# A change to a kernel

A Trainium2 kernel in raw Bass. Each change is traced through the code before it is run; then its result is given, and at the end why.

## The inputs

From the reference program:

~~~python
D_MODEL = 1024
BATCH = 1
SEQ = 256
DEPTH = 2
N_EVEN = (DEPTH + 1) // 2
N_ODD = DEPTH // 2
A_WIDTH = D_MODEL // 2
A_HEADS = 4
A_HEAD_DIM = A_WIDTH // A_HEADS
MLSTM_CHUNK = 128
CONV_WIDTH = 5
B_WIDTH = D_MODEL - A_WIDTH
B_GROUPS = 4
B_GROUP_DIM = B_WIDTH // B_GROUPS
SGU_CHUNK = 128
AB_IN = 4 * A_WIDTH + 4 * A_HEADS + 2 * B_WIDTH
C_HEADS = 16
C_NOPE = 64
C_ROPE = 32
C_V = 64
Q_LORA = 384
KV_LORA = 256
C_IN = Q_LORA + KV_LORA + C_ROPE
ROPE_BASE = 10000.0
Q_BLOCK = 128
D_FF = 4 * D_MODEL
EPS = 1e-6
DEPTH_2 = 1
N_HEADS = 16
HEAD_DIM = D_MODEL // N_HEADS
N_MIXERS = 2
CHUNK = 64
LEFT_CHUNKS = 8
BAND = (LEFT_CHUNKS + 1) * CHUNK
REL_CLIP = 128
N_REL = (CHUNK - 1) + REL_CLIP + 1
D_FF_2 = int(math.ceil(D_MODEL * 8 / 3 / 256) * 256)
N_A_LAYERS = (DEPTH_2 + N_MIXERS - 1) // N_MIXERS
RMS_EPS = 1e-6
_drawn_inputs = setup_inputs
def setup_inputs(seed=0):
    out = dict(first_inputs(seed))
    for name, value in second_inputs(seed + 1).items():
        if name != "x":
            out[name + "_2"] = value
    return out
def setup_inputs(seed=0):
    import zlib
    import numpy as np
    out = dict(_drawn_inputs(seed))
    spreads = {}
    factors = {'ab_norm': 2.903,
     'ab_head_g': 7.141,
     'ab_v_g': 7.022,
     'ab_bs': 7.614,
     'c_norm': 8.0,
     'c_q_g': 8.0,
     'c_kv_g': 8.0,
     'g_pre_mix_2': 3.263,
     'g_post_mix_2': 3.514,
     'g_pre_ffn_2': 3.67,
     'g_post_ffn_2': 4.847}
    for name, (base, spread) in spreads.items():
        noise = np.random.default_rng([zlib.crc32(name.encode()), seed]).standard_normal(out[name].shape)
        drawn = base * np.exp(spread * noise) if base else spread * noise
        out[name] = __import__('jax').numpy.asarray(drawn.astype(out[name].dtype))
    for name, factor in factors.items():
        out[name] = (out[name] * factor).astype(out[name].dtype)
    return out
~~~

## The kernel

This version passes the check below. Parts that the changes do not touch are left out, as marked.

~~~python
import math
from contextlib import ExitStack
import concourse.bass as bass
import numpy as np
from concourse import mybir
F32 = mybir.dt.float32
F32R = mybir.dt.float32r
I32 = mybir.dt.int32
ALU = mybir.AluOpType
ACT = mybir.ActivationFunctionType
AX = mybir.AxisListType
P = 128
D = 1024
KB = D // P
S = 256
TB = S // P
PIECE = 2048
# ... lines 18 to 22 left out
B_W, B_G = 512, 4
C_H, C_NOPE, C_ROPE, C_V = 16, 64, 32, 64
C_QK = C_NOPE + C_ROPE
HALF = C_ROPE // 2
# ... lines 27 to 39 left out
P_QK, P_VA, P_VB, P_U, P_OA, P_AOUT = 0, 4, 6, 8, 10, 12
# ... lines 41 to 44 left out
P_COUT = P_UKV + 2
# ... lines 46 to 49 left out
P_GLU = P_O2 + 4
PIECES = P_GLU + 3 * GC
QK_ORDER = (0, 2, 1, 3)
T_AB, T_AMIX, T_FFN0, T_C, T_LAT, T_CMIX, T_FFN1, T_2, T_2MIX, T_GLU = range(10)
# ... lines 54 to 62 left out
VEC = {"ab_norm": 0, "ab_head_g": 8, "ab_bs": 12, "c_norm": 16, "c_q_g": 24, "c_kv_g": 27,
# ... lines 64 to 80 left out
PAIRS = {t: (2, 3, 0, 1) if t == T_AMIX else tuple(range(T_BANKS[t])) for t in range(len(T_BANKS))}
# ... lines 82 to 87 left out
def build(nc, d, out):
    ctx = ExitStack()
    with ctx:
# ... lines 91 to 95 left out
        raw = sb("raw", [P, RING, PIECE])
        w_hi = sb("w_hi", [P, RING, PIECE], F32R)
        w_lo = sb("w_lo", [P, RING, PIECE], F32R)
# ... lines 99 to 101 left out
        h_hi, h_lo = h_both[:, :, 0, :], h_both[:, :, 1, :]
# ... lines 103 to 162 left out
        ws_raw = g_act[:, 2, :].rearrange("p (g t) -> p g t", g=B_G)
# ... lines 164 to 217 left out
        first_half = sem("first_half")
        arrived = [sem(f"arrived{i}") for i in range(RING)]
        hi_ready = sem("hi_ready")
        lo_ready = sem("lo_ready")
        hi_half = sem("hi_half")
        lo_half = sem("lo_half")
        piece_used = sem("piece_used")
        x_loaded = [sem(f"x_loaded{tb}") for tb in range(TB)]
        norm_loaded = sem("norm_loaded")
        vecs_loaded = sem("vecs_loaded")
        ws_loaded = sem("ws_loaded")
# ... lines 229 to 255 left out
        h_hi_ready = sem("h_hi_ready")
# ... lines 257 to 323 left out
        def rows_of(w, k0, k1):
            return w.rearrange("(k p) n -> p k n", p=P)[:, k0:k1, :]
        def cols_of(w, k0, k1, c0, c1):
            return w.rearrange("(k p) n -> p k n", p=P)[:, k0:k1, c0:c1]
        ab_w, c_w, qkv = d["ab_w_in"][0], d["c_w_in"][0], d["w_qkv_2"][0]
        SRC = {}
        for j in range(4):
            SRC[P_QK + j] = cols_of(ab_w, 0, KB, QK_ORDER[j] * CH, (QK_ORDER[j] + 1) * CH)
        for first, c0 in ((P_VA, 1024), (P_OA, 1536), (P_U, w_uv0), (P_VB, w_uv0 + B_W)):
            for j in range(2):
                half = 1 - j if first == P_OA else j
                SRC[first + j] = cols_of(ab_w, 4 * half, 4 * half + 4, c0, c0 + 512)
        for first, w in ((P_AOUT, d["ab_w_out"][0]), (P_COUT, d["c_w_out"][0]), (P_O2, d["w_o_2"][0])):
            for j in range(4):
                rows = PAIRS[T_AMIX][j] if first == P_AOUT else j
                SRC[first + j] = rows_of(w, 2 * rows, 2 * rows + 2)
        for j, (k0, k1) in enumerate(((0, 3), (3, 6), (6, 8))):
            SRC[P_CIN + j] = rows_of(c_w, k0, k1)
        for j in range(2):
            SRC[P_UKV + j] = cols_of(d["c_w_ukv"][0], 0, 2, j * 1024, (j + 1) * 1024)
        for j in range(3):
            SRC[P_UQ + j] = cols_of(d["c_w_uq"][0], 0, 3, j * 512, (j + 1) * 512)
        for j in range(8):
            c0 = (j % 2) * D + (j // 2) * CH
            SRC[P_QK2 + j] = cols_of(qkv, 0, KB, c0, c0 + CH)
        for n in range(2):
            for j in range(2):
                SRC[P_V2 + 2 * n + j] = cols_of(qkv, 4 * j, 4 * j + 4, 2 * D + n * 512, 2 * D + (n + 1) * 512)
        def width(n):
            if n in SRC:
                return SRC[n].shape[1] * SRC[n].shape[2]
            return PIECE
# ... lines 356 to 367 left out
        def t_base(t):
            return sum(T_BANKS[:t])
# ... lines 370 to 375 left out
        def bank(b, n=1):
            return psum[:, b:b + n, :].rearrange("p b c -> p (b c)")
# ... lines 378 to 383 left out
        def col(name, i):
            c = VEC[name] + i
            return cols[:, c:c + 1]
        def gain(t, k):
            if t == T_AB:
                return col("ab_norm", k)
# ... lines 390 to 404 left out
        def load_vec(engine, name):
            r0, v = VEC[name], d[name]
            if name == "ab_conv":
                v = v[0].rearrange("w (k p) -> (w k) p", p=P)
            elif name == "ab_bs":
                v = v[0]
            elif name == "final_norm":
                v = v.rearrange("(k p) -> k p", p=P)
            else:
                v = v.rearrange("l (k p) -> (l k) p", p=P)
            return engine.dma_start(vecs[r0:r0 + v.shape[0], :], v)
        block = ctx.enter_context(nc.Block())
        @block.sync
        def _(sp):
            def load(n, slot, src, wide=PIECE, a=None):
                if not (isinstance(n, int) and n < RING):
                    sp.wait_ge(lo_ready, n - RING + 1)
                dst = raw[:, slot, 0:wide].rearrange("p (a b) -> p a b", a=a)
                sp.dma_start(dst, src).then_inc(arrived[slot], 16)
            def load_static(n):
                load(n, n % RING, SRC[n], width(n), SRC[n].shape[1])
            def ffn(first, w1, w2):
# ... lines 427 to 429 left out
                with sp.Fori(0, (FC - 1) // 3) as i:
# ... lines 431 to 436 left out
            def glu(first):
# ... lines 438 to 440 left out
                load(first, first % RING, wg[:, :, 0:CH], a=KB)
                load(first + 1, (first + 1) % RING, wu[:, :, 0:CH], a=KB)
                with sp.Fori(0, GC - 1) as c:
                    n = first + 2
                    load(n + 3 * c, n % RING, wg[:, :, bass.ds((c + 1) * CH, CH)], a=KB)
                    load(n + 1 + 3 * c, (n + 1) % RING, wu[:, :, bass.ds((c + 1) * CH, CH)], a=KB)
                    load(n + 2 + 3 * c, (n + 2) % RING, wd[:, bass.ds(2 * c, 2), :], a=2)
# ... lines 448 to 469 stand in the diff
            sp.dma_start(pos_i[:, :], d["positions"][0].rearrange("(t p) -> p t", p=P),
                         allow_slow_non_contiguous=True).then_inc(pos_loaded, 16)
            sp.dma_start(rel_t[:, :], d["rel_bias_2"][0]).then_inc(rel_loaded, 16)
            for n in range(RING + 3, P_FFN0):
                load_static(n)
            ffn(P_FFN0, d["ffn_w1"][0], d["ffn_w2"][0])
            for n in range(P_CIN, P_FFN1):
# ... lines 477 to 482 left out
            for tb in range(TB):
                for half in range(2):
                    cs = slice(half * 512, (half + 1) * 512)
                    sp.wait_ge(x_ready, X_AT["out"] + 2 * tb + half + 1)
                    sp.dma_start(out_v[:, tb, cs], x[:, tb, cs]).then_inc(x_stored, 16)
            sp.wait_ge(x_stored, 16 * 2 * TB)
# ... lines 489 to 602 left out
        def _(act):
# ... lines 604 to 608 left out
            def hi(n):
                if n >= PIECES:
                    return
                act.wait_ge(arrived[n % RING], 16 * (n // RING + 1))
                if n >= RING:
                    act.wait_ge(piece_used, n - RING + 1)
                for dst, src in zip(views(n, w_hi, False), views(n, raw, True)):
                    ins = act.activation(dst, src, ACT.Copy)
                ins.then_inc(hi_ready, 1)
            def hi_quarter(n, c):
                if c == 0:
                    act.wait_ge(arrived[n % RING], 16 * (n // RING + 1))
                    act.wait_ge(piece_used, n - RING + 1)
                cs = slice(c * PIECE // 4, (c + 1) * PIECE // 4)
                ins = act.activation(w_hi[:, n % RING, cs], raw[:, n % RING, cs], ACT.Copy)
                if c == 3:
                    ins.then_inc(hi_ready, 1)
            def hi_loop(n0, i):
                slot = n0 % RING
                act.wait_ge(arrived[slot], 16 * (n0 // RING + 1) + 32 * i)
                act.wait_ge(piece_used, n0 - RING + 1 + 6 * i)
                act.activation(w_hi[:, slot, :], raw[:, slot, :], ACT.Copy).then_inc(hi_ready, 1)
            def turn(t, *part_of):
                part_of = part_of or (None,)
                for at, q in list(enumerate(PAIRS[t]))[slice(*part_of)]:
                    act.wait_ge(turned, turned_base(t) + at + 1)
                    if t == T_FFN0 and q == PAIRS[T_AMIX][3]:
                        act.wait_ge(piece_used, P_AOUT + 4)
                    for k in range(2 * q, min(2 * q + 2, T_BLOCKS[t])):
                        g = gain(t, k)
                        ins = act.activation(h_hi[:, k, :], bank(4 + q)[:, (k % 2) * S:(k % 2 + 1) * S], ACT.Copy,
                                             scale=1.0 if g is None else g)
                    ins.then_inc(h_hi_ready, 1)
            def mix_hi(t, q, pv, b):
                act.wait_ge(pv, 4 * q + 4)
                act.activation(mix_part(t, q, h_hi, g_hi), blocks(b), ACT.Copy).then_inc(h_hi_ready, 1)
# ... lines 645 to 655 left out
            def row_out(n, b):
                act.wait_ge(row_spread, n + 1)
                act.activation(r_row[:, :], bank(b)[:, 0:S], ACT.Copy).then_inc(row_ready, 1)
            def rs(name, i=0):
                c = JOBS[name][0] + i
                return rstd[:, c:c + 1]
            load_vec(act, "ab_norm").then_inc(norm_loaded, 16)
            act.dma_start(gw_raw[:, :, :], w_in[:, :, 4 * A_W:4 * A_W + 16]).then_inc(gw_loaded, 16)
# ... lines 664 to 684 stand in the diff
            act.activation(cols[:, KB:], bank(3)[:, KB:VECS], ACT.Copy).then_inc(cols_ready, 1)
            act.wait_ge(gate_abs, 1)
            step(act.activation(g_exp[0:ROWS, :], g_abs[0:ROWS, :], ACT.Exp, scale=-1.0))
            act.activation(g_ln[0:ROWS, :], g_exp[0:ROWS, :], ACT.Ln, bias=1.0).then_inc(gate_ln, 1)
            def silu(j):
                act.wait_ge(conv_done, j + 1)
                act.wait_ge(conv_pool, j + 1)
# ... lines 692 to 694 left out
            def conv_taps(j):
# ... lines 696 to 699 left out
                for t in range(TAPS):
                    dst = taps[:, j % 2, (t - 1) * S:t * S] if t else qk_conv[:, b, :]
                    ins = act.activation(dst, qk_pad[:, b, t:t + S], ACT.Copy, scale=col("ab_conv", 8 * t + b))
                ins.then_inc(taps_ready, 1)
            hi(P_QK + RING)
            for j in range(1, 4):
                hi(P_QK + j + RING)
                conv_taps(j - 1)
            act.wait_ge(rstd_ready, JOB_AT["ab1"] + 1)
            hi(P_VA + RING)
# ... lines 710 to 713 left out
            for tb in range(TB):
                act.activation(v_ext[:, tb, :, 0:A_D], bank(4 + tb).rearrange("p (h e) -> p h e", h=A_H), ACT.Copy,
                               scale=rs(f"ab{tb}"))\
                    .then_inc(evac_v, 1)
            hi(P_VA + 1 + RING)
            act.wait_ge(cols_turned, 1)
            tc = bank(6)[:, 0:4 * ROWS].rearrange("p (q t e) -> p q t e", q=2, t=TB)
            act.activation(a_col[:, :, :], tc[:, 0], ACT.Copy).then_inc(gcols_ready, 1)
# ... lines 722 to 733 left out
            hi(P_VB + RING)
# ... lines 735 to 738 left out
            hi(P_VB + 1 + RING)
# ... lines 740 to 743 left out
            hi(P_U + RING)
# ... lines 745 to 748 left out
            hi(P_U + 1 + RING)
            hi(P_OA + RING)
            turn(T_AMIX, 0, 2)
# ... lines 752 to 754 left out
            hi(P_OA + 1 + RING)
            hi(P_AOUT + RING)
            turn(T_AMIX, 2, 4)
            for j in range(1, 3):
                hi(P_AOUT + j + RING)
# ... lines 760 to 762 left out
            def ffn(first, hb, t, jobs, x_at, between=None):
                turn(t)
                hi(first + RING - 1)
                squares_x(jobs, x_at, (3, 4))
                def hidden(c, r):
                    act.wait_ge(mul_out, hb + c + 1)
                    act.activation(g_hi[:, r, :], g_mul[:, r, :], ACT.Copy).then_inc(g_hi_ready, 1)
                hidden(0, 0)
                hi(first + RING)
                def chunk(c, j, i):
                    n = first + 1 + 2 * j
                    hidden(c + 1, (j + 1) % 3)
                    if isinstance(i, int):
                        hi(n + 6 * i + RING)
                        hi(n + 6 * i + 1 + RING)
# ... lines 778 to 788 left out
            turn(T_C)
            hi(P_CIN + RING - 1)
            squares_x(("c0", "c1"), X_AT["c"], (3, 4))
            act.wait_ge(rstd_ready, JOB_AT["c1"] + 1)
            hi(P_CIN + RING)
# ... lines 794 to 797 left out
            def turn_latent_q(tb):
                for n, ks in enumerate(LATENT_Q):
                    act.wait_ge(turned, turned_base(T_LAT) + 2 * tb + n + 1)
                    for k in ks:
                        b, at = LATENT_AT[k]
                        ins = act.activation(h_hi[:, k, tb * P:(tb + 1) * P],
                                             bank(b)[:, at + tb * P:at + (tb + 1) * P], ACT.Copy,
                                             scale=gain(T_LAT, k))
                    ins.then_inc(h_hi_ready, 1)
            def turn_latent_kv():
                act.wait_ge(turned, turned_base(T_LAT + 1))
                for k in LATENT_KV:
                    b, at = LATENT_AT[k]
                    ins = act.activation(h_hi[:, k, :], bank(b)[:, at:at + S], ACT.Copy, scale=gain(T_LAT, k))
                ins.then_inc(h_hi_ready, 1)
            turn_latent_q(0)
            squares_latent(0)
            hi(P_CIN + 1 + RING)
            turn_latent_q(1)
            squares_latent(1)
            hi(P_CIN + 2 + RING)
            def q_out(j):
                act.wait_ge(piece_used, P_UQ + j + 1)
                act.wait_ge(q_scaled, 2)
                for tb in range(TB):
                    ins = act.activation(q_tok[:, tb, j * 512:(j + 1) * 512], bank(UQ_BANKS[j] + tb), ACT.Copy,
# ... lines 824 to 826 left out
            hi(P_UQ + RING)
            act.wait_ge(krr_turned, 1)
            act.activation(krT[C_NOPE:C_QK, :], psum[C_NOPE:C_QK, 4, 0:S], ACT.Copy).then_inc(krT_ready, 1)
            turn_latent_kv()
            for j in range(1, 3):
                q_out(j)
                hi(P_UQ + j + RING)
            def k_out(j):
                act.wait_ge(k_made, j + 1)
                act.activation(kfT[0:C_NOPE, 8 * j:8 * j + 8:2, :],
                               bank((6, 2)[j], 2)[0:C_NOPE, :].rearrange("p (h t) -> p h t", h=4), ACT.Copy)\
                    .then_inc(evac_k, 1)
            def qf_out(n):
                act.wait_ge(qf_turned, n + 1)
                act.activation(qfT[0:C_QK, 2 * n:2 * n + 2, :],
                               bank(QF_BANKS[n])[0:C_QK, :].rearrange("p (h t) -> p h t", h=2), ACT.Copy)\
# ... lines 843 to 852 left out
            for half in range(TB):
                ins = act.activation(v_tok[:, half, 512:], bank(4 + half), ACT.Copy)
# ... lines 855 to 863 left out
            def copy_pc(h):
# ... lines 865 to 867 left out
                act.activation(probT_of(h), bank(2 + h % 2), ACT.Copy).then_inc(at_ptsb[0], 1)
# ... lines 869 to 880 left out
            for j in range(3):
                hi(P_COUT + j + RING)
            ffn(P_FFN1, FC, T_FFN1, ("ffn10", "ffn11"), X_AT["ffn1"])
            turn(T_2)
            hi(P_V2 + RING - 1)
            squares_x(("fin0", "fin1"), X_AT["fin"], (3, 4))
            hi(P_V2 + RING)
            squares_x(("pre0", "pre1"), X_AT["pre"])
            for n in range(2):
# ... lines 890 to 893 left out
                for tb in range(TB):
                    act.activation(v2[:, tb, n * 512:(n + 1) * 512], bank(2 * n + tb), ACT.Copy,
                                   scale=r_both[:, tb:tb + 1]).then_inc(evac_v2, 1)
                hi(P_V2 + 2 * n + 1 + RING)
                if n == 0:
                    hi(P_V2 + 2 + RING)
            def copy_pt(h):
# ... lines 901 to 903 left out
                act.activation(probT_of(h)[:, 0:3 * P], bank(4 + h % 2)[:, 0:3 * P], ACT.Copy).then_inc(at_ptsb[1], 1)
# ... lines 905 to 912 left out
            for j in range(8):
# ... lines 914 to 921 left out
                if j < 7:
                    hi(P_QK2 + j + RING)
# ... lines 924 to 937 left out
            hi(P_O2 + RING)
# ... lines 939 to 948 left out
            def turn_glu(tb):
                for q in range(KB // 2):
                    act.wait_ge(turned, turned_base(T_GLU) + tb * KB // 2 + q + 1)
                    for k in (2 * q, 2 * q + 1):
                        at = (k % 2) * S + tb * P
                        ins = act.activation(h_hi[:, k, tb * P:(tb + 1) * P], bank(4 + q)[:, at:at + P], ACT.Copy,
                                             scale=gain(T_GLU, k))
                    ins.then_inc(h_hi_ready, 1)
            squares_0(4, "pm0", 1.0)
            hi(P_GLU)
# ... lines 959 to 961 left out
            hi(P_GLU + 1)
            turn_glu(1)
            squares_x(("glu0", "glu1"), X_AT["glu"])
            hi(P_GLU + RING - 1)
# ... lines 966 to 970 left out
            def glu_hi(c, r):
                act.wait_ge(mul_out, hb + c + 1)
                act.activation(g_hi[:, r, :], g_mul[:, r, :], ACT.Copy).then_inc(g_hi_ready, 1)
            silu_glu(0, 0)
            hi(first + RING)
            glu_hi(0, 0)
            hi(first + 1 + RING)
            def glu_chunk(c, j, i):
                n = first + 2 + 3 * j
                silu_glu(c + 1, (j + 1) % 2)
                ahead = hi if isinstance(i, int) else hi_loop
# ... lines 982 to 998 left out
        def _(dve):
# ... lines 1000 to 1004 left out
            def lo(n):
                if n >= PIECES:
                    return
                dve.wait_ge(hi_ready, n + 1)
                for dst, src, high in zip(views(n, w_lo, False), views(n, raw, True), views(n, w_hi, False)):
                    ins = dve.tensor_tensor(dst, src, high, ALU.subtract)
                ins.then_inc(lo_ready, 1)
            def lo_quarter(n, c):
                if c == 0:
                    dve.wait_ge(hi_ready, n + 1)
                cs = slice(c * width(n) // 4, (c + 1) * width(n) // 4)
                ins = dve.tensor_tensor(w_lo[:, n % RING, cs], raw[:, n % RING, cs], w_hi[:, n % RING, cs],
                                        ALU.subtract)
                if c == 3:
                    ins.then_inc(lo_ready, 1)
            def lo_loop(n0, i):
                slot = n0 % RING
                dve.wait_ge(hi_ready, n0 + 1 + 6 * i)
                dve.tensor_tensor(w_lo[:, slot, :], raw[:, slot, :], w_hi[:, slot, :], ALU.subtract)\
                    .then_inc(lo_ready, 1)
            def turn(t, *part_of):
                part_of = part_of or (None,)
                for at, q in list(enumerate(PAIRS[t]))[slice(*part_of)]:
                    dve.wait_ge(h_hi_ready, t_base(t) + at + 1)
                    for k in range(2 * q, min(2 * q + 2, T_BLOCKS[t])):
                        g = gain(t, k)
                        ins = dve.scalar_tensor_tensor(
                            out=h_lo[:, k, :], in0=bank(4 + q)[:, (k % 2) * S:(k % 2 + 1) * S],
                            scalar=1.0 if g is None else g, in1=h_hi[:, k, :], op0=ALU.mult, op1=ALU.subtract)
                    ins.then_inc(h_lo_ready, 1)
# ... lines 1035 to 1049 left out
            def seam(stage, last, t, jobs=None):
# ... lines 1051 to 1055 left out
                turn(t, 0, 1)
                residual(stage, last, 1, 1, jobs)
                turn(t, 1, 2)
                lo_quarter(last + 2, 2)
                turn(t, 2, 4)
# ... lines 1061 to 1063 left out
                    dve.tensor_scalar(diag[:, tb, :], ident[:, :], cols_of_r[tb], None, ALU.mult)\
                        .then_inc(diag_ready, 1)
            step(dve.memset(qk_pad[:, :, 0:PAD], 0.0))
            step(dve.memset(qk_pad[:, :, PAD + S:], 0.0))
            step(dve.memset(v_ext[:, :, :, A_D:A_D + 1], 1.0))
            step(dve.memset(ones_row[0:ROWS, :], 1.0))
            for t in (cumf, m_row):
# ... lines 1071 to 1092 stand in the diff
            fg = f_row[0:ROWS, :]
            step(dve.tensor_tensor(fg, bank(7)[0:ROWS, 0:S], r_row[0:ROWS, :], ALU.mult))
            dve.tensor_tensor(i_row[0:ROWS, :], bank(7)[2 * QUAD:2 * QUAD + ROWS, 0:S],
                              r_row[2 * QUAD:2 * QUAD + ROWS, :], ALU.mult)
            step(dve.tensor_scalar(fg, fg, gb_col[0:ROWS, 1:2], None, ALU.add))
            dve.scalar_tensor_tensor(out=g_abs[0:ROWS, :], in0=fg, scalar=-1.0, in1=fg, op0=ALU.mult, op1=ALU.max)\
                .then_inc(gate_abs, 1)
            lo(2)
            dve.wait_ge(cols_ready, 2)
            dve.tensor_tensor(gain2[:, :], cols[:, VEC["final_norm"]:VEC["final_norm"] + KB],
                              cols[:, VEC["g_pre_mix_2"]:VEC["g_pre_mix_2"] + KB], ALU.mult)
            dve.wait_ge(gate_ln, 1)
            step(dve.scalar_tensor_tensor(out=fg, in0=fg, scalar=0.0, in1=g_ln[0:ROWS, :], op0=ALU.min,
                                          op1=ALU.subtract))
            one = ones_row[0:ROWS, :]
            fore, back_ = slice(0, A_H), slice(QUAD, ROWS)
            step(dve.tensor_tensor_scan(cumf[fore, :], one[fore, :], f_row[fore, :], 0.0, ALU.mult, ALU.add))
            step(dve.tensor_tensor_scan(cumf[back_, ::-1], one[back_, :], f_row[back_, ::-1], 0.0, ALU.mult, ALU.add))
            step(dve.scalar_tensor_tensor(out=a_row[0:ROWS, :], in0=i_row[0:ROWS, :], scalar=gb_col[0:ROWS, 0:1],
                                          in1=cumf[0:ROWS, :], op0=ALU.add, op1=ALU.subtract))
# ... lines 1113 to 1116 left out
            def qk_out(j):
                dve.wait_ge(piece_used, P_QK + j + 1)
# ... lines 1119 to 1136 left out
            lo(3)
            qk_out(1)
            lo(4)
            conv(0)
            qk_out(2)
            lo(5)
            conv(1)
            qk_out(3)
            lo(6)
            lo(7)
            conv(2)
            lo(8)
# ... lines 1149 to 1198 left out
            lo(P_VB + RING)
            for u in range(2 * A_H):
# ... lines 1201 to 1205 left out
                if u == 2:
                    lo(P_VB + 1 + RING)
                if u == 4:
                    lo(P_U + RING)
                if u == 5:
                    lo(P_U + 1 + RING)
# ... lines 1212 to 1216 left out
            turn(T_AMIX, 0, 2)
            c1 = JOBS["ha"][0]
            dve.tensor_reduce(ssq[:, c1:c1 + 8], sq_g, AX.X, ALU.add).then_inc(ss_dve, 1)
            lo(P_OA + RING)
# ... lines 1221 to 1225 left out
            lo(P_OA + 1 + RING)
            turn(T_AMIX, 2, 4)
            lo(P_AOUT + RING)
# ... lines 1229 to 1251 left out
            lo(P_FFN0)
            seam(0, P_AOUT + 3, T_FFN0)
            def ffn(first, hb, t_next, jobs, stage, between=None):
                lo(first + RING - 1)
                def low(c, r):
                    dve.wait_ge(mul_out, hb + c + 1)
                    dve.wait_ge(g_hi_ready, hb + c + 1)
                    dve.tensor_tensor(g_lo[:, r, :], g_mul[:, r, :], g_hi[:, r, :], ALU.subtract)\
# ... lines 1260 to 1274 left out
                lo(first + RING)
                if between:
                    between()
                for c in range(1, FC):
                    n = first + 2 * c - 1
                    hidden(c, n)
                    lo(n + RING)
                    if c < FC - 1:
                        lo(n + 1 + RING)
# ... lines 1284 to 1286 left out
            lo(P_CIN - 1 + RING)
            def rope(first, second, out_lo, out_hi, cos, sin, t):
# ... lines 1289 to 1292 left out
                dve.tensor_tensor(out_lo, t[0], t[1], ALU.subtract)
                return dve.tensor_tensor(out_hi, t[2], t[3], ALU.add)
            def turn_latent_q(tb):
                for n, ks in enumerate(LATENT_Q):
                    dve.wait_ge(h_hi_ready, t_base(T_LAT) + 2 * tb + n + 1)
                    for k in ks:
                        b, at = LATENT_AT[k]
                        ins = dve.scalar_tensor_tensor(
                            out=h_lo[:, k, tb * P:(tb + 1) * P], in0=bank(b)[:, at + tb * P:at + (tb + 1) * P],
                            scalar=gain(T_LAT, k), in1=h_hi[:, k, tb * P:(tb + 1) * P], op0=ALU.mult,
                            op1=ALU.subtract)
                    ins.then_inc(h_lo_ready, 1)
            def turn_latent_kv():
                dve.wait_ge(h_hi_ready, t_base(T_LAT + 1))
                for k in LATENT_KV:
                    b, at = LATENT_AT[k]
                    ins = dve.scalar_tensor_tensor(
                        out=h_lo[:, k, :], in0=bank(b)[:, at:at + S],
                        scalar=gain(T_LAT, k), in1=h_hi[:, k, :], op0=ALU.mult, op1=ALU.subtract)
# ... lines 1312 to 1337 left out
            cs = [trig[:, i].unsqueeze(2).to_broadcast([P, TB, C_H, HALF]) for i in range(2)]
            dve.wait_ge(evac_q, 3)
            for tb in range(TB):
                rope(qv[:, tb, :, C_NOPE:C_NOPE + HALF], qv[:, tb, :, C_NOPE + HALF:],
                     qv[:, tb, :, C_NOPE:C_NOPE + HALF], qv[:, tb, :, C_NOPE + HALF:],
                     cs[0][:, tb], cs[1][:, tb], [t[:, tb] for t in rp]).then_inc(q_roped, 1)
# ... lines 1344 to 1361 left out
            def mix_lo(t, q, b):
                dve.wait_ge(h_hi_ready, t_base(t) + q + 1)
                dve.tensor_tensor(mix_part(t, q, h_lo, g_lo), blocks(b), mix_part(t, q, h_hi, g_hi), ALU.subtract)\
# ... lines 1365 to 1390 left out
            for j in range(2):
                lo(P_COUT + j + RING)
            seam(2, P_COUT + 3, T_FFN1)
            ffn(P_FFN1, FC, T_2, ("ffn10", "ffn11"), 3)
            lo(P_V2 + RING - 1)
            dve.wait_ge(rows2_loaded, 48)
            for tb in range(TB):
                rs_wait(f"fin{tb}")
                for half in range(2):
                    cs = slice(half * 512, (half + 1) * 512)
                    dve.scalar_tensor_tensor(out=x[:, tb, cs], in0=x[:, tb, cs], scalar=rs(f"fin{tb}"),
                                             in1=fin_row[:, cs], op0=ALU.mult, op1=ALU.mult).then_inc(x_ready, 1)
# ... lines 1403 to 1408 left out
            for j in range(4):
                lo(P_V2 + j + RING)
# ... lines 1411 to 1423 left out
            for j in range(8):
# ... lines 1425 to 1438 left out
                if j < 7:
                    lo(P_QK2 + j + RING)
# ... lines 1441 to 1445 left out
            lo(P_O2 + 2)
            mix_lo(T_2MIX, 2, OUT2[2])
            mix_lo(T_2MIX, 3, OUT2[3])
            lo(P_O2 + RING)
            def add_normed(tb, job):
                rs_wait(job)
                for half in range(2):
                    cs = slice(half * 512, (half + 1) * 512)
                    dve.scalar_tensor_tensor(out=x[:, tb, cs], in0=xn[:, tb, cs], scalar=rs(job),
                                             in1=x[:, tb, cs], op0=ALU.mult, op1=ALU.add).then_inc(x_ready, 1)
# ... lines 1456 to 1460 left out
            def weigh_1(job, pre, row, half):
                dve.wait_ge(ss_act, SS_ACT.index(job + ("h", "")[half]) + 1)
                cs = slice(half * 512, (half + 1) * 512)
                return dve.scalar_tensor_tensor(out=xn[:, 1, cs], in0=bank(2 + half), scalar=pre,
                                                in1=row[:, cs], op0=ALU.mult, op1=ALU.mult)
            def turn_glu(tb):
                for q in range(KB // 2):
                    dve.wait_ge(h_hi_ready, t_base(T_GLU) + tb * KB // 2 + q + 1)
                    for k in (2 * q, 2 * q + 1):
                        at = (k % 2) * S + tb * P
                        ins = dve.scalar_tensor_tensor(
                            out=h_lo[:, k, tb * P:(tb + 1) * P], in0=bank(4 + q)[:, at:at + P], scalar=gain(T_GLU, k),
                            in1=h_hi[:, k, tb * P:(tb + 1) * P], op0=ALU.mult, op1=ALU.subtract)
                    ins.then_inc(h_lo_ready, 1)
            post_norm_0("pm0", 1.0, pm_row)
            lo(P_GLU)
# ... lines 1477 to 1481 left out
            lo(P_GLU + 1)
            rs_wait("glu1")
            diagonal([rs("glu0"), rs("glu1")])
            lo(P_GLU + RING - 1)
# ... lines 1486 to 1495 left out
            def glu_lo(c, r):
                dve.wait_ge(g_hi_ready, hb + c + 1)
                dve.tensor_tensor(g_lo[:, r, :], g_mul[:, r, :], g_hi[:, r, :], ALU.subtract).then_inc(g_lo_ready, 1)
            dve.wait_ge(row_ready, 3)
            glu_scale(0, 0, first, 0)
            lo(first + RING)
            glu_mul(0, 0, first + 1)
            glu_lo(0, 0)
            lo(first + 1 + RING)
            def glu_chunk(c, j, i):
                n = first + 2 + 3 * j
                r = (j + 1) % 2
                ahead = lo if isinstance(i, int) else lo_loop
# ... lines 1509 to 1528 left out
        def _(pe):
            def product(dst, stat, mov, first, last, shared=False):
                pe.matmul(dst, stat[0], mov[0], start=first, stop=False, skip_group_check=shared)
                pe.matmul(dst, stat[0], mov[1], start=False, stop=False, skip_group_check=shared)
                return pe.matmul(dst, stat[1], mov[0], start=False, stop=last, skip_group_check=shared)
            def h_block(k, tb=None, t=None):
                if tb is None:
                    return h_hi[:, k, :], h_lo[:, k, :]
                if t == T_2MIX:
                    return [mix_part(t, k // 2, a, b)[:, k % 2, tb * P:(tb + 1) * P]
                            for a, b in ((h_hi, g_hi), (h_lo, g_lo))]
                return h_hi[:, k, tb * P:(tb + 1) * P], h_lo[:, k, tb * P:(tb + 1) * P]
            def split(n):
                pe.wait_ge(lo_ready, n + 1)
# ... lines 1543 to 1548 left out
                        ins.then_inc(turned, 1)
            def turn_late(x_at):
                turn_x(x_at, 0, 1, 3)
                turn_x(x_at, 1, 1, 4)
            def turn(t, parts=None):
                n = T_BLOCKS[t]
                if parts is None:
# ... lines 1556 to 1562 stand in the diff
                        pe.wait_ge(xn_ready, XN_AT[t] + count)
                    for k in range(k0, k1):
                        at = (k % 2) * S + tb * P
                        ins = pe.transpose(bank(4 + k // 2)[:, at:at + P],
                                           (x if t == T_AB else xn)[:, tb, k * P:(k + 1) * P], ident[:, :])
                        if tb == TB - 1 and (k % 2 or k == n - 1):
                            ins.then_inc(turned, 1)
            def h_wait(t, k):
                pe.wait_ge(h_lo_ready, t_base(t) + PAIRS[t].index(k // 2) + 1)
            def stationary_slice(slot, t, b, i, between=None, first_use=False):
                wh = w_hi[:, slot, :].rearrange("p (k c) -> p k c", k=KB)
                wl = w_lo[:, slot, :].rearrange("p (k c) -> p k c", k=KB)
                f = i // 2
                for k in range((i % 2) * KB // 2, (i % 2 + 1) * KB // 2):
                    if first_use and f == 0 and k % 2 == 0:
                        h_wait(t, k)
                    ins = product(bank(b)[:, f * S:(f + 1) * S],
                                  (wh[:, k, f * P:(f + 1) * P], wl[:, k, f * P:(f + 1) * P]),
# ... lines 1581 to 1588 left out
            def stationary_both(slot, b):
                wh = w_hi[:, slot, :].rearrange("p (k c) -> p k c", k=KB)
                wl = w_lo[:, slot, :].rearrange("p (k c) -> p k c", k=KB)
                for f in range(2):
                    cs = slice(f * P, (f + 1) * P)
                    for k in range(KB):
                        pe.matmul(bank(b + f), wh[:, k, cs], h_both[:, k, :, :].rearrange("p u s -> p (u s)"),
                                  start=k == 0, stop=False, skip_group_check=True)
                        ins = pe.matmul(bank(b + f)[:, 0:S], wl[:, k, cs], h_hi[:, k, :],
                                        start=False, stop=k == KB - 1, skip_group_check=True)
                ins.then_inc(piece_used, 1)
            def stationary_seam(slot, t, b, x_at):
                wh = w_hi[:, slot, :].rearrange("p (k c) -> p k c", k=KB)
                wl = w_lo[:, slot, :].rearrange("p (k c) -> p k c", k=KB)
                for q in range(KB // 2):
                    h_wait(t, 2 * q)
                    for f in range(2):
                        for k in (2 * q, 2 * q + 1):
                            ins = product(bank(b)[:, f * S:(f + 1) * S],
                                          (wh[:, k, f * P:(f + 1) * P], wl[:, k, f * P:(f + 1) * P]),
# ... lines 1609 to 1612 left out
            def moving_slice(first, j, banks, i, t=None, half=None):
                if i == 0:
                    split(first + j)
                wh, wl = part(w_hi, first + j, 4), part(w_lo, first + j, 4)
                tb = i // 2
                if t is not None and tb == 0:
                    h_wait(t, 4 * j + 2 * (i % 2))
                for k in (2 * (i % 2), 2 * (i % 2) + 1):
                    ins = product(bank(banks[tb]), h_block(4 * (j if half is None else half) + k, tb),
                                  (wh[:, k, :], wl[:, k, :]), j == 0 and k == 0, j == 1 and k == 3)
# ... lines 1623 to 1628 left out
            def out_cols(act_of, n_slot, tb, h, first, last):
                wh = w_hi[:, n_slot, :].rearrange("p (k c) -> p k c", k=2)
                wl = w_lo[:, n_slot, :].rearrange("p (k c) -> p k c", k=2)
                for k in range(2):
                    ins = product(bank(2 * tb + h), act_of(k, tb),
                                  (wh[:, k, h * 512:(h + 1) * 512], wl[:, k, h * 512:(h + 1) * 512]),
# ... lines 1635 to 1661 left out
            def mixed(t, j):
                k0 = 2 * PAIRS[t][j]
                return lambda k, tb: h_block(k0 + k, tb, t)
            def mixed_wait(first, t, j):
                split(first + j)
                h_wait(t, 2 * PAIRS[t][j])
# ... lines 1668 to 1671 left out
            def spread_row(n, b):
                pe.wait_ge(diag_ready, 2 * n + 2)
                for tb in range(TB):
                    ins = pe.matmul(bank(b)[:, tb * P:(tb + 1) * P], ones[:, :], diag[:, tb, :], start=True, stop=True)
                ins.then_inc(row_spread, 1)
            def warm(n, b=2):
                for _ in range(n):
                    pe.matmul(bank(b)[:, 0:P], ones[:, :], ones[:, :], start=True, stop=True)
            pe.wait_ge(ones_ready, 1)
            warm(4)
            pe.wait_ge(ident_ready, 1)
# ... lines 1683 to 1711 stand in the diff
                              (gw_hi[:, k, 0:3 * QUAD + A_H], gw_lo[:, k, 0:3 * QUAD + A_H]), h_block(k),
                              k == 0, k == KB - 1)
            ins.then_inc(gates_done, 1)
            pe.wait_ge(ws_loaded, 16)
            for g in range(B_G):
# ... lines 1717 to 1722 stand in the diff
            pe.wait_ge(cols_ready, 2)
            stationary((P_QK + 2) % RING, T_AB, QK_ORDER[2])
            split(P_QK + 3)
            stationary((P_QK + 3) % RING, T_AB, QK_ORDER[3])
            pe.wait_ge(rows_ready, 1)
            pe.wait_ge(row_ready, 1)
            for q, rows in enumerate((a_row, mt_row)):
# ... lines 1730 to 1785 left out
            for j in range(2):
                for i in range(4):
# ... lines 1788 to 1794 left out
                    if j == 1 and i == 1:
                        turn(T_AMIX, parts=[(0, 4, 8, None), (1, 4, 8, None)])
            def turn_heads():
                pe.wait_ge(unit_done, 2 * A_H)
                turn(T_AMIX, parts=[(0, 0, 4, 1), (1, 0, 4, 2)])
# ... lines 1800 to 1832 left out
            def turn_latent(tb, k0, k1):
                pe.wait_ge(xn_ready, XN_AT[T_LAT] + (2 if k0 else 0) + tb + 1)
                for k in range(k0, k1):
# ... lines 1836 to 1840 left out
            def latent_wait(n):
                pe.wait_ge(h_lo_ready, t_base(T_LAT) + n + 1)
            def latent_in(j, tb):
                n, (k0, k1) = P_CIN + j, ((0, 3), (3, 6), (6, 8))[j]
                wh, wl = part(w_hi, n, k1 - k0), part(w_lo, n, k1 - k0)
                for k in range(k0, k1):
                    if j == 1 and tb == 1 and k == k0 + 1:
                        turn_latent(0, 0, 3)
                    if tb == 0:
                        h_wait(T_C, k)
                    for b, c0, c1 in ((0, 0, Q_LORA), (1, Q_LORA, C_IN)):
                        ins = product(bank(2 * tb + b)[:, 0:c1 - c0], h_block(k, tb),
                                      (wh[:, k - k0, c0:c1], wl[:, k - k0, c0:c1]), k == 0, k == KB - 1)
# ... lines 1854 to 1864 left out
            for j in range(3):
                n = P_UQ + j
                split(n)
                wh, wl = part(w_hi, n, 3), part(w_lo, n, 3)
                if j:
                    pe.wait_ge(latent_read, j)
                for tb in range(TB):
# ... lines 1872 to 1879 left out
                    for k in range(3):
# ... lines 1881 to 1884 left out
                        ins = product(bank(UQ_BANKS[j] + tb), h_block(k, tb), (wh[:, k, :], wl[:, k, :]),
# ... lines 1886 to 1902 left out
            for j in range(2):
                n = P_UKV + j
                split(n)
                wh, wl = part(w_hi, n, 2), part(w_lo, n, 2)
                pe.wait_ge(evac_q, 2 + j)
                for pair in range(4):
                    hs = slice(pair * P, (pair + 1) * P)
                    for k in range(2):
                        ins = product(bank((6, 2)[j], 2)[:, pair * S:(pair + 1) * S],
                                      (wh[:, k, hs], wl[:, k, hs]), h_block(3 + k), k == 0, k == 1)
# ... lines 1913 to 1918 left out
                for tb in range(TB):
                    for k in range(2):
                        ins = product(bank((0, 4)[j] + tb), h_block(3 + k, tb), (wh[:, k, 512:], wl[:, k, 512:]),
# ... lines 1922 to 1947 left out
            def c_pv(h):
# ... lines 1949 to 1953 left out
                if h % 4 == 1 and h >= 8:
                    h_wait(T_CMIX, 2 * (h // 4 - 2))
# ... lines 1956 to 1967 left out
            def c_out(j, tb, h, ks=(0, 1)):
                wh = w_hi[:, (P_COUT + j) % RING, :].rearrange("p (k c) -> p k c", k=2)
                wl = w_lo[:, (P_COUT + j) % RING, :].rearrange("p (k c) -> p k c", k=2)
                cs = slice(h * 512, (h + 1) * 512)
# ... lines 1972 to 2078 left out
            h_wait(T_2MIX, 2)
# ... lines 2080 to 2111 left out
            wh = w_hi[:, P_GLU % RING, :].rearrange("p (k c) -> p k c", k=KB)
            wl = w_lo[:, P_GLU % RING, :].rearrange("p (k c) -> p k c", k=KB)
            for q in range(KB // 2):
                pe.wait_ge(h_lo_ready, t_base(T_GLU) + KB // 2 + q + 1)
# ... lines 2116 to 2180 left out
~~~

## The check

Each version is built for the chip and then run in the instruction-level simulator with its race detector on. The run must end, and the outputs must be finite and agree with the reference within bounds. A version can fail by a data race, a semaphore race, a deadlock, NaN or inf, wrong values, a read of memory that it has not written, or a refusal by the build. The simulator fills memory that was never written with NaN and refuses most reads of bytes that still belong to an earlier tile.

## Change 1, to the kernel above

~~~diff
--- before.py
+++ after.py
@@ -448,22 +448,22 @@
                 n = first + 3 * GC - 1
                 load(n, n % RING, wd[:, 2 * GC - 2:2 * GC, :], a=2)
             x_v = d["x"][0].rearrange("(t p) c -> p t c", p=P)
-            for tb in range(TB):
-                sp.dma_start(x[:, tb, :], x_v[:, tb, :]).then_inc(x_loaded[tb], 16)
             halves = raw[:, 0, :].rearrange("p (k c) -> p k c", k=KB)
-            sp.dma_start(halves[:, 0:KB // 2, :], SRC[P_QK][:, 0:KB // 2, :]).then_inc(first_half, 16)
-            sp.dma_start(halves[:, KB // 2:, :], SRC[P_QK][:, KB // 2:, :]).then_inc(arrived[0], 16)
+            for c in range(2):
+                cs, ks = slice(c * D // 2, (c + 1) * D // 2), slice(c * KB // 2, (c + 1) * KB // 2)
+                sp.dma_start(x[:, :, cs], x_v[:, :, cs]).then_inc(x_loaded[c], 16)
+                sp.dma_start(halves[:, ks, :], SRC[P_QK][:, ks, :]).then_inc((first_half, arrived[0])[c], 16)
             for n in range(1, RING):
                 load_static(n)
+            for name in VEC:
+                if name != "ab_norm":
+                    load_vec(sp, name).then_inc(vecs_loaded, 16)
+            sp.dma_start(ws_raw[:, :, :], d["ab_ws"][0].rearrange("g t s -> t g s")).then_inc(ws_loaded, 16)
             sp.wait_ge(rows_zero, 1)
             for g in range(4):
                 q, back = g % 2, g // 2
                 sp.dma_start(gb_col[back * QUAD:back * QUAD + A_H, q:q + 1],
                              d["ab_gate_b"][0, g * A_H:(g + 1) * A_H].unsqueeze(1)).then_inc(ab_small, 16)
-            sp.dma_start(ws_raw[:, :, :], d["ab_ws"][0].rearrange("g t s -> t g s")).then_inc(ws_loaded, 16)
-            for name in VEC:
-                if name != "ab_norm":
-                    load_vec(sp, name).then_inc(vecs_loaded, 16)
             for n in range(RING, RING + 3):
                 load_static(n)
             sp.dma_start(vg_row, d["ab_v_g"][0].partition_broadcast(P)).then_inc(vg_loaded, 16)
@@ -664,21 +664,22 @@
             act.wait_ge(vecs_turned, 1)
             act.activation(cols[:, 0:KB], bank(0)[:, 0:KB], ACT.Copy).then_inc(cols_ready, 1)
             act.wait_ge(cols_ready, 1)
-            for c in range(2):
-                turn(T_AB, 2 * c, 2 * c + 2)
-                act.wait_ge((first_half, arrived[0])[c], 16)
-                cs = slice(c * PIECE // 2, (c + 1) * PIECE // 2)
-                act.activation(w_hi[:, 0, cs], raw[:, 0, cs], ACT.Copy).then_inc((hi_half, hi_ready)[c], 1)
+            turn(T_AB, 0, 3)
+            act.wait_ge(arrived[0], 16)
+            act.activation(w_hi[:, 0, PIECE // 2:], raw[:, 0, PIECE // 2:], ACT.Copy).then_inc(hi_ready, 1)
+            turn(T_AB, 3, 4)
             act.wait_ge(gw_loaded, 16)
             act.wait_ge(gw_zero, 1)
             for q in range(2):
                 ins = act.activation(gate_groups(q, gw_hi), gate_groups(q, None), ACT.Copy)
             ins.then_inc(gw_hi_ready, 1)
+            for c in range(2):
+                act.wait_ge(x_loaded[c], 16)
             for tb in range(TB):
-                act.wait_ge(x_loaded[tb], 16)
                 squares(x[:, tb, :], JOBS["ab0"][0] + tb)
-            hi(1)
-            hi(2)
+            act.wait_ge(arrived[2], 16)
+            act.wait_ge(hi_half, 2)
+            act.activation(w_hi[:, 2, :], raw[:, 2, :], ACT.Copy).then_inc(hi_ready, 2)
             row_out(0, 6)
             act.wait_ge(vecs_turned, 2)
             act.activation(wsT[:, :, :], bank(1).rearrange("p (g t) -> p g t", g=B_G), ACT.Copy)
@@ -1071,22 +1072,30 @@
                 step(dve.memset(t[0:ROWS, :], 0.0))
             dve.memset(gb_col[0:ROWS, :], 0.0).then_inc(rows_zero, 1)
             dve.wait_ge(cols_ready, 1)
-            for c in range(2):
-                turn(T_AB, 2 * c, 2 * c + 2)
+            def low_half(c):
                 cs = slice(c * PIECE // 2, (c + 1) * PIECE // 2)
                 dve.wait_ge((hi_half, hi_ready)[c], 1)
                 dve.tensor_tensor(w_lo[:, 0, cs], raw[:, 0, cs], w_hi[:, 0, cs], ALU.subtract)\
                     .then_inc((lo_half, lo_ready)[c], 1)
+            dve.wait_ge(first_half, 16)
+            dve.tensor_copy(w_hi[:, 0, 0:PIECE // 2], raw[:, 0, 0:PIECE // 2]).then_inc(hi_half, 1)
+            low_half(0)
+            turn(T_AB, 0, 3)
+            low_half(1)
+            turn(T_AB, 3, 4)
             dve.wait_ge(gw_hi_ready, 1)
             dve.wait_ge(gw_zero, 2)
             for q in range(2):
                 ins = dve.tensor_tensor(gate_groups(q, gw_lo), gate_groups(q, None), gate_groups(q, gw_hi),
                                         ALU.subtract)
             ins.then_inc(gw_ready, 1)
+            dve.wait_ge(arrived[1], 16)
+            dve.tensor_copy(w_hi[:, 1, :], raw[:, 1, :]).then_inc(hi_half, 1)
+            dve.wait_ge(hi_half, 2)
+            dve.tensor_tensor(w_lo[:, 1, :], raw[:, 1, :], w_hi[:, 1, :], ALU.subtract).then_inc(lo_ready, 1)
             dve.wait_ge(ident_ready, 1)
             rs_wait("ab1")
             diagonal([rs("ab0"), rs("ab1")])
-            lo(1)
             dve.wait_ge(gates_done, 1)
             dve.wait_ge(row_ready, 1)
             dve.wait_ge(ab_small, 64)
@@ -1556,7 +1565,7 @@
                     parts = [(tb, 0, n, tb + 1) for tb in range(TB)]
                 for tb, k0, k1, count in parts:
                     if t == T_AB:
-                        pe.wait_ge(x_loaded[tb], 16)
+                        pe.wait_ge(x_loaded[k0 // (KB // 2)], 16)
                     elif count is None:
                         pe.wait_ge(sgu_read, 2)
                     else:
@@ -1683,29 +1692,32 @@
             pe.wait_ge(norm_loaded, 16)
             pe.transpose(bank(0)[:, 0:KB], vecs[0:KB, :], ident[0:KB, 0:KB]).then_inc(vecs_turned, 1)
             warm(3)
-            turn(T_AB)
-            warm(8)
+            def turn_first(c):
+                turn(T_AB, [(tb, k, k + 2, None) for k in (4 * c, 4 * c + 2) for tb in range(TB)])
+            turn_first(0)
+            warm(4)
             pe.wait_ge(cols_ready, 1)
             wh = w_hi[:, 0, :].rearrange("p (k c) -> p k c", k=KB)
             wl = w_lo[:, 0, :].rearrange("p (k c) -> p k c", k=KB)
             for g in range(2):
                 for term in range(3):
-                    if term == 0:
-                        pe.wait_ge((hi_half, hi_ready)[g], 1)
-                        pe.wait_ge(h_hi_ready, t_base(T_AB) + 2 * g + 2)
-                    if term == 2:
-                        pe.wait_ge((lo_half, lo_ready)[g], 1)
-                    for f in range(2):
-                        for k in range(4 * g, 4 * g + 4):
-                            if term == 1 and f == 0 and k % 2 == 0:
-                                h_wait(T_AB, k)
-                            ins = pe.matmul(bank(0)[:, f * S:(f + 1) * S],
-                                            (wl if term == 2 else wh)[:, k, f * P:(f + 1) * P],
-                                            (h_lo if term == 1 else h_hi)[:, k, :],
-                                            start=term == 0 and f == 0 and k == 0,
-                                            stop=term == 2 and k == KB - 1, skip_group_check=True)
+                    if term < 2:
+                        pe.wait_ge(((hi_half, hi_ready), (lo_half, lo_ready))[term][g], 1)
+                    for q in (2 * g, 2 * g + 1):
+                        if term == 0:
+                            pe.wait_ge(h_hi_ready, t_base(T_AB) + q + 1)
+                        if term == 2:
+                            h_wait(T_AB, 2 * q)
+                        for f in range(2):
+                            for k in (2 * q, 2 * q + 1):
+                                ins = pe.matmul(bank(0)[:, f * S:(f + 1) * S],
+                                                (wl if term == 1 else wh)[:, k, f * P:(f + 1) * P],
+                                                (h_lo if term == 2 else h_hi)[:, k, :],
+                                                start=term == 0 and f == 0 and k == 0,
+                                                stop=term == 2 and k == KB - 1, skip_group_check=True)
+                    if g == 0 and term == 0:
+                        turn_first(1)
             ins.then_inc(piece_used, 1)
-            spread_row(0, 6)
             pe.wait_ge(gw_ready, 1)
             for k in range(KB):
                 ins = product(bank(7)[0:3 * QUAD + A_H, 0:S],
@@ -1717,6 +1729,7 @@
                 pe.transpose(bank(1)[:, g * P:(g + 1) * P], ws_raw[:, g, :], ident[:, :])
             pe.wait_ge(vecs_loaded, 16 * (len(VEC) - 1))
             pe.transpose(bank(3)[:, 0:VECS], vecs[:, :], ident[0:VECS, 0:VECS]).then_inc(vecs_turned, 1)
+            spread_row(0, 6)
             split(P_QK + 1)
             stationary((P_QK + 1) % RING, T_AB, QK_ORDER[1])
             split(P_QK + 2)
~~~

### Trace

1. The diff, hunk by hunk.
 - SP: `x` is loaded by column halves. `x_loaded[c]` now counts columns 512c to 512c+511 of both row blocks, and each half is followed by half of piece 0 (`first_half`, then `arrived[0]`). The loads of `vecs` and `ws_raw` move above `sp.wait_ge(rows_zero, 1)`.
 - ACT: `turn(T_AB, 0, 3)`, second half of piece 0, `turn(T_AB, 3, 4)`. Both `x_loaded` waits come before the squares. `hi(1)` and `hi(2)` become one copy of slot 2 with `hi_ready` += 2.
 - DVE: makes the hi of piece 0's first half and of piece 1 (`hi_half` += 1 each). The low part of piece 1 is written inline, ahead of `diagonal`.
 - PE, `turn`: the `x_loaded` index is now `k0 // (KB // 2)`.
 - PE, first product: transposes are split in two (banks 4,5 then 6,7), terms reordered, `spread_row(0, 6)` moved below the transposes into banks 1 and 3.

2. Loads of `x`. Both sides of `sp.dma_start(x[:, :, cs], x_v[:, :, cs])` have shape [128, 2, 512]. Partitions lie in dim 0 and the last dim is contiguous. Each semaphore belongs to one DMA, so 16 means landed. Pieces 0 to 3 (`ks` 0:4) are raw bytes 0:1024 in elements, the same cut as `0:PIECE // 2`.

3. Do all printed users wait for the right half? `turn_first(0)` gives (0,0,2), (1,0,2), (0,2,4), (1,2,4); `k0 // 4` is 0. `turn_first(1)` has k0 of 4 and 6, index 1. Transposes read columns k·128 to (k+1)·128, so k 0..3 lie in half 0 and k 4..7 in half 1. ACT's squares read whole rows, and ACT now waits for both. Pool's lines are left out, so a use of `x_loaded` there cannot be seen.

4. Moved `vecs` and `ws_raw` loads. What did `rows_zero` protect? The printed DVE steps before it clear `qk_pad`, `v_ext`, `ones_row`, `cumf`, `m_row` and `gb_col`. `gb_col`'s DMA remains below the wait. `ws_raw` is a view of `g_act`, which is not among those names; allocations are left out. PE still waits `ws_loaded` 16 and `vecs_loaded` 16·(len−1).

5. Startup order, looking for a cycle.
 - PE: `turn_first(0)` raises `turned` to 1 and 2 (increment on tb 1, odd k), then waits `cols_ready`.
 - ACT: turns 0 and 1 raise `h_hi_ready` to 2, then it waits for `turned` 3.
 - DVE: after `cols_ready` it waits `first_half`, copies, `hi_half` = 1, then `low_half(0)` raises `lo_half`.
 - PE, g 0, term 0: needs `hi_half` 1 and `h_hi_ready` 1 and 2, all available, then runs `turn_first(1)`; `turned` reaches 4.
 - ACT: turn 2, then `arrived[0]`, second half, `hi_ready` = 1, turn 3.
 - DVE: low turns 0, 1, 2 need `h_hi_ready` 1..3; `low_half(1)` needs `hi_ready` 1; turn 3 needs `h_hi_ready` 4.
 - PE, g 0: term 1 needs `lo_half` 1; term 2 needs `h_lo_ready` 1 and 2. g 1: `hi_ready` 1, `h_hi_ready` 3 and 4, `lo_ready` 1, `h_lo_ready` 3 and 4.
 Every wait looks at something produced without PE's later work; there is no cycle here.

6. Continue the chain. ACT makes `gw_hi`, does both squares, then waits `hi_half` 2. DVE reaches that copy after the gate lows (`gw_hi_ready`), before `rs_wait("ab1")`, so it does not need ACT's slot 2 copy. ACT then adds 2, making `hi_ready` 3. DVE's `diagonal` needs the statistic from the squares, already issued. PE does gates on `gw_ready`, transposes on DMA semaphores, then `spread_row` on `diag_ready` 2. ACT's `row_out(0, 6)` waits `row_spread`, then `vecs_turned` 2, already met. DVE waits `gates_done`, `row_ready`, `ab_small` 64. SP reaches the `gb_col` loads after `rows_zero`, with no piece wait before them. This closes without a hang.

7. Could a counter be met by the wrong increment? `hi_half` is raised only by DVE now; ACT's old increment is gone. Value 1 means piece 0's first half, value 2 piece 1. `hi_ready` is raised only by ACT: 1, then 3. `lo(2)` waits for 3. Nobody printed waits for 2, since `lo(1)` is removed. `lo_ready` runs 1 (`low_half(1)`), 2 (inline piece 1), 3 (`lo(2)`). The later `hi(3)` gives 4, matching `lo(3)`.

8. Ordering of piece data. DVE's low operations on piece 0's first half and on piece 1 read `w_hi` that DVE just wrote. The Trainium skill (VectorE, perf modes) warns that a same-engine read after write needs a semaphore. `dve.wait_ge((hi_half, hi_ready)[c], 1)` and `dve.wait_ge(hi_half, 2)` supply it. PE's `split(P_QK + 1)` waits `lo_ready` 2, which comes after DVE passed `hi_half` 2, so slot 1's hi is ordered. `split(P_QK + 2)` waits 3, behind `hi_ready` 3 from ACT's copy. The loop strides (32 arrivals per 6 pieces) give RING 3; SP's reload of slot 1 (n = 4) waits `lo_ready` 2 and slot 2 (n = 5) waits 3, after both readers of raw.

9. Operands. Piece 1 is 8 × 256 = 2048 wide, the whole slot. `dve.tensor_copy(w_hi..., raw...)` writes an F32R tensor from F32 in SBUF; DVE already writes `w_lo`, also F32R, from arithmetic. The hi need only be what PE reads, since low is computed from the stored hi.

10. PSUM bank 0. ACT reads `bank(0)[:, 0:KB]` before `cols_ready` 1, which PE awaits. The Trainium skill (PSUM) says a first matmul's flag clears bits over the whole bank and quadrants. Only g 0, term 0, f 0, k 0 starts, so f 1's columns overwrite on first touch and add afterwards. All three terms over k 0..7 are present: hi·hi, lo·hi, hi·lo. Transposes between them go to banks 6 and 7.

11. Banks 4 to 7. Banks 6 and 7 are transposed while ACT and DVE read 4 and 5, which are different banks. DVE enters each bank only after ACT's `h_hi_ready` for it. Gates in bank 7 and the spread in bank 6 follow `h_wait(T_AB, 6)`, so all four banks have been read by then.

12. Removed order: earlier, the transposes into banks 1 and 3 followed `spread_row`, hence the squares. Do the squares use those banks? The body of `squares` is left out, so a scratch there cannot be judged. ACT's reads of banks 1 and 3 follow `vecs_turned` 2, and PE's next use follows `cols_ready` 2. `warm(4)` uses bank 2, with no reader until the product placed there.

13. Weighing: no fault follows from the printed lines. The riskiest new access is DVE writing `w_hi` slot 1 while PE and ACT rely on it; `dve.wait_ge(hi_half, 2)` before the inline `lo_ready` increment, together with ACT's `hi_half` wait before its double increment, closes it. What remains are unseen `squares` scratch and Pool lines. The forecast is that the version passes.

Verdict before the run: it passes the check (chance of passing: 83 in 100).

### Result

The version passed the check. It also gave the right result on a Trainium2 chip.

## Why change 1 passed

A near version failed with a semaphore race:

~~~text
SemaphoreRace: DVE (I-1620) waits for semaphore $104 hi_ready >= 2, which can be met by DVE (I-1618) (incremented it to 2) and also by Activation (I-608) (incremented it to 3): on hardware the wait may pass after either.
~~~

From that version to this one:

~~~diff
--- before.py
+++ after.py
@@ -678,5 +678,7 @@
             for tb in range(TB):
                 squares(x[:, tb, :], JOBS["ab0"][0] + tb)
-            hi(2)
+            act.wait_ge(arrived[2], 16)
+            act.wait_ge(hi_half, 2)
+            act.activation(w_hi[:, 2, :], raw[:, 2, :], ACT.Copy).then_inc(hi_ready, 2)
             row_out(0, 6)
             act.wait_ge(vecs_turned, 2)
@@ -1089,6 +1091,7 @@
             ins.then_inc(gw_ready, 1)
             dve.wait_ge(arrived[1], 16)
-            dve.tensor_copy(w_hi[:, 1, :], raw[:, 1, :]).then_inc(hi_ready, 1)
-            lo(1)
+            dve.tensor_copy(w_hi[:, 1, :], raw[:, 1, :]).then_inc(hi_half, 1)
+            dve.wait_ge(hi_half, 2)
+            dve.tensor_tensor(w_lo[:, 1, :], raw[:, 1, :], w_hi[:, 1, :], ALU.subtract).then_inc(lo_ready, 1)
             dve.wait_ge(ident_ready, 1)
             rs_wait("ab1")
~~~

The easiest place to break is the hi part of piece 1, which moves to DVE, as does that of piece 0's first half, while ACT keeps making the other hi parts. Both engines would then count on one semaphore.

The near version did that. DVE's piece 1 copy ended in `.then_inc(hi_ready, 1)`, followed by `lo(1)`, which waits for `hi_ready` 2, while ACT ran `hi(2)` with nothing ordering it after DVE's copy. The message names DVE's increment to 2 and Activation's to 3 as able to meet `hi_ready >= 2`. I-1618 is likely the piece 1 copy and I-608 likely ACT's slot 2 copy. Were ACT's increment to land first, value 2 would not prove that `w_hi` slot 1 is written (not run).

This version gives the copy `.then_inc(hi_half, 1)`, and `dve.wait_ge(hi_half, 2)` guards the subtraction. By the printed lines only DVE raises `hi_half` and only ACT raises `hi_ready`, by 1 for piece 0 and then by 2. ACT's own `act.wait_ge(hi_half, 2)` makes `hi_ready` 3 cover piece 1 as well.

The deciding rule, that an increment which a wait did not count, but which could meet it in place of one it counted, must be ordered after that wait or after the increments it counted, is the one behind the message. The need for a semaphore between DVE's copy and its subtraction comes from the Trainium skill's VectorE page.

The trace in hindsight. The forecast was right. Step 7 decided it: `hi_half` raised only by DVE, `hi_ready` only by ACT at 1 and then 3. Step 8 added the wait between DVE's own write and read. Step 13 is loose: in "while PE and ACT rely on it", ACT relies on that write only through the count, since its new copy reads `raw` slot 2 and writes `w_hi` slot 2; its `hi_half` wait orders the counts. Step 13 names the slot 1 data as the risk, whereas the near version failed on the shared count, which step 7 had closed. Step 2 misnames its range: `ks` 0:4 selects k blocks 0 to 3 of piece 0, which are elements 0 to 1023 of the slot, not pieces and not bytes. Step 4's "clear" is wrong for `v_ext` and `ones_row`, whose printed memsets write 1.0. Neither slip touches the verdict.

Steps 3, 4 and 12 left Pool's use of `x_loaded`, the place of `ws_raw` and the scratch of `squares` to lines left out. The check found no fault there, and the chip run gave right values.

To carry over. When one piece of a stream is moved to a second engine, list every increment of the stream's semaphore by engine and check for each wait that every increment it does not count, but which could meet it in place of one it counts, is ordered after the wait or after the increments it counts; a separate semaphore for the moved piece, with the first engine adding the missing count after waiting on it, keeps the totals.
